# Feed-forward output product: rotation over five PSUM banks, with the matching vector-engine drain and weight-cut placement

A Trainium2 kernel in raw Bass, reviewed for correctness before it was run.

## The reference

~~~python
import jax, jax.numpy as jnp
from jax import lax
import numpy as np
D_MODEL = 1024
BATCH = 1
SEQ = 1024
DEPTH = 2
DEC_BATCH = 8
DEC_SEQ = 16
PAST_LEN = 512
CHUNK = 64
N_LEFT_CHUNKS = 8
BAND_PAST = N_LEFT_CHUNKS * CHUNK
A_HEADS = 8
A_HEAD_DIM = 64
A_WIDTH = A_HEADS * A_HEAD_DIM
MAX_REL = 128
B_WIDTH = D_MODEL - A_WIDTH
CONV_WIDTH = 31
C_HEADS = 8
C_KEY_DIM = 128
C_VAL_DIM = D_MODEL // C_HEADS
C_WIDTH = C_HEADS * C_VAL_DIM
D_FF = ((8 * D_MODEL // 3 + 255) // 256) * 256
N_EVEN = (DEPTH + 1) // 2
N_ODD = DEPTH // 2
EPS = 1e-6
NEG = -1e30
kernel_name = "hybrid_chunk_stream_encoder_step"
def rmsnorm(x, g):
    xf = x.astype(jnp.float32)
    y = xf * lax.rsqrt(jnp.mean(xf * xf, axis=-1, keepdims=True) + EPS)
    return (y * g.astype(jnp.float32)).astype(x.dtype)
def layernorm(x, g, b):
    xf = x.astype(jnp.float32)
    mu = jnp.mean(xf, axis=-1, keepdims=True)
    var = jnp.mean(jnp.square(xf - mu), axis=-1, keepdims=True)
    y = (xf - mu) * lax.rsqrt(var + EPS)
    return (y * g.astype(jnp.float32) + b.astype(jnp.float32)).astype(x.dtype)
def rel_bias_lookup(rel_bias, rel):
    return rel_bias[:, jnp.clip(rel, -MAX_REL, MAX_REL) + MAX_REL].astype(jnp.float32)
def band_attention_prompt(q, k, v, rel_bias):
    Bsz, T, H, Dh = q.shape
    nc = T // CHUNK
    band = BAND_PAST + CHUNK
    kp = jnp.pad(k, ((0, 0), (BAND_PAST, 0), (0, 0), (0, 0)))
    vp = jnp.pad(v, ((0, 0), (BAND_PAST, 0), (0, 0), (0, 0)))
    qc = q.reshape(Bsz, nc, CHUNK, H, Dh).swapaxes(0, 1)
    offs_q = jnp.arange(CHUNK)
    offs_k = jnp.arange(band)
    bias = rel_bias_lookup(rel_bias, offs_q[:, None] + BAND_PAST - offs_k[None, :])
    scale = A_HEAD_DIM ** -0.5
    def one_chunk(args):
        c, qb = args
        start = c * CHUNK
        kb = lax.dynamic_slice_in_dim(kp, start, band, axis=1)
        vb = lax.dynamic_slice_in_dim(vp, start, band, axis=1)
        valid = (start - BAND_PAST + offs_k) >= 0
        s = jnp.einsum('bqhd,bkhd->bhqk', qb, kb).astype(jnp.float32) * scale + bias[None]
        s = jnp.where(valid[None, None, None, :], s, NEG)
        p = jax.nn.softmax(s, axis=-1).astype(vb.dtype)
        return jnp.einsum('bhqk,bkhd->bqhd', p, vb)
    out = lax.map(one_chunk, (jnp.arange(nc), qc))
    return out.swapaxes(0, 1).reshape(Bsz, T, H, Dh)
def band_attention_sample(q, k_new, v_new, k_cache, v_cache, rel_bias):
    W = k_cache.shape[1]
    L = q.shape[1]
    k = jnp.concatenate([k_cache.astype(k_new.dtype), k_new], axis=1)
    v = jnp.concatenate([v_cache.astype(v_new.dtype), v_new], axis=1)
    rel = (W + jnp.arange(L))[:, None] - jnp.arange(W + L)[None, :]
    bias = rel_bias_lookup(rel_bias, rel)
    s = jnp.einsum('bqhd,bkhd->bhqk', q, k).astype(jnp.float32) * (A_HEAD_DIM ** -0.5) + bias[None]
    p = jax.nn.softmax(s, axis=-1).astype(v.dtype)
    return jnp.einsum('bhqk,bkhd->bqhd', p, v)
def conv_module(pre_glu, conv_hist, conv_w, conv_b, ln_g, ln_b):
    a, g = jnp.split(pre_glu, 2, axis=-1)
    u = a * jax.nn.sigmoid(g)
    u_ext = jnp.concatenate([conv_hist.astype(u.dtype), u], axis=1)
    y = lax.conv_general_dilated(u_ext, conv_w[:, None, :].astype(u.dtype), window_strides=(1,),
                                 padding='VALID', dimension_numbers=('NWC', 'WIO', 'NWC'),
                                 feature_group_count=B_WIDTH) + conv_b
    y = jax.nn.silu(layernorm(y, ln_g, ln_b))
    return y, u_ext[:, -(CONV_WIDTH - 1):]
def mixer_ab(h, k_cache, v_cache, conv_hist, w_in, rel_bias, conv_w, conv_b, ln_g, ln_b, w_out):
    Bsz, T, _ = h.shape
    z = h @ w_in
    q = z[..., :A_WIDTH].reshape(Bsz, T, A_HEADS, A_HEAD_DIM)
    k = z[..., A_WIDTH:2 * A_WIDTH].reshape(Bsz, T, A_HEADS, A_HEAD_DIM)
    v = z[..., 2 * A_WIDTH:3 * A_WIDTH].reshape(Bsz, T, A_HEADS, A_HEAD_DIM)
    pre_glu = z[..., 3 * A_WIDTH:]
    if k_cache is None:
        att = band_attention_prompt(q, k, v, rel_bias)
        keep = min(BAND_PAST, T)
        new_k, new_v = k[:, T - keep:], v[:, T - keep:]
        conv_hist = jnp.zeros((Bsz, CONV_WIDTH - 1, B_WIDTH), h.dtype)
    else:
        att = band_attention_sample(q, k, v, k_cache, v_cache, rel_bias)
        new_k, new_v = k, v
    conv_out, new_hist = conv_module(pre_glu, conv_hist, conv_w, conv_b, ln_g, ln_b)
    out = jnp.concatenate([att.reshape(Bsz, T, A_WIDTH), conv_out], axis=-1) @ w_out
    return out, new_k, new_v, new_hist
def hgrn2_chunk(S, q, k, v, logf):
    L = q.shape[1]
    G = jnp.cumsum(logf, axis=1)
    causal = jnp.tril(jnp.ones((L, L), dtype=bool))
    diff = G[:, :, None] - G[:, None, :]
    decay = jnp.exp(jnp.where(causal[None, :, :, None, None], diff, -jnp.inf))
    A = jnp.einsum('bthk,bshk,btshk->bhts', q, k, decay)
    o = jnp.einsum('bhts,bshv->bthv', A, v) + jnp.einsum('bthk,bhkv->bthv', q * jnp.exp(G), S)
    GL = G[:, -1]
    kd = k * jnp.exp(GL[:, None] - G)
    S_new = jnp.exp(GL)[..., None] * S + jnp.einsum('bshk,bshv->bhkv', kd, v)
    return S_new, o
def mixer_c(h, S0, w_in, lb, gn_g, w_out):
    Bsz, T, _ = h.shape
    z = h @ w_in
    qx, fx, ix, gx = jnp.split(z, 4, axis=-1)
    hk = (Bsz, T, C_HEADS, C_KEY_DIM)
    q = qx.reshape(hk).astype(jnp.float32)
    f = lb + (1.0 - lb) * jax.nn.sigmoid(fx.reshape(hk).astype(jnp.float32))
    logf = jnp.log(f)
    k = 1.0 - f
    v = ix.reshape(Bsz, T, C_HEADS, C_VAL_DIM).astype(jnp.float32)
    if S0 is None:
        nc = T // CHUNK
        def to_chunks(a):
            return a.reshape(Bsz, nc, CHUNK, *a.shape[2:]).swapaxes(0, 1)
        def step(S, xs):
            qc, kc, vc, lc = xs
            return hgrn2_chunk(S, qc, kc, vc, lc)
        S_init = jnp.zeros((Bsz, C_HEADS, C_KEY_DIM, C_VAL_DIM), jnp.float32)
        S, o = lax.scan(step, S_init, (to_chunks(q), to_chunks(k), to_chunks(v), to_chunks(logf)))
        o = o.swapaxes(0, 1).reshape(Bsz, T, C_HEADS, C_VAL_DIM)
    else:
        S, o = hgrn2_chunk(S0.astype(jnp.float32), q, k, v, logf)
    o = rmsnorm(o, gn_g).reshape(Bsz, T, C_WIDTH).astype(h.dtype) * jax.nn.silu(gx)
    return o @ w_out, S.astype(h.dtype)
def swiglu(h, w_in, w_out):
    a, b = jnp.split(h @ w_in, 2, axis=-1)
    return (jax.nn.silu(a) * b) @ w_out
def setup_inputs(seed: int = 0) -> dict:
    key = jax.random.key(seed)
    ks = jax.random.split(key, 24)
    f32 = jnp.float32
    nrm = lambda k, shp, s: jax.random.normal(k, shp, f32) * s
    wa = min(BAND_PAST, PAST_LEN)
    return {
        "x_prompt": nrm(ks[0], (BATCH, SEQ, D_MODEL), 1.0),
        "x_sample": nrm(ks[1], (DEC_BATCH, DEC_SEQ, D_MODEL), 1.0),
        "cache_a_k": nrm(ks[2], (N_EVEN, DEC_BATCH, wa, A_HEADS, A_HEAD_DIM), 1.0),
        "cache_a_v": nrm(ks[3], (N_EVEN, DEC_BATCH, wa, A_HEADS, A_HEAD_DIM), 1.0),
        "state_conv": nrm(ks[4], (N_EVEN, DEC_BATCH, CONV_WIDTH - 1, B_WIDTH), 0.5),
        "state_hgrn": nrm(ks[5], (N_ODD, DEC_BATCH, C_HEADS, C_KEY_DIM, C_VAL_DIM), 0.5),
        "attn_norm": 1.0 + nrm(ks[6], (DEPTH, D_MODEL), 0.02),
        "ffn_norm": 1.0 + nrm(ks[7], (DEPTH, D_MODEL), 0.02),
        "final_norm": 1.0 + nrm(ks[8], (D_MODEL,), 0.02),
        "w_in_ab": nrm(ks[9], (N_EVEN, D_MODEL, 3 * A_WIDTH + 2 * B_WIDTH), D_MODEL ** -0.5),
        "rel_bias": nrm(ks[10], (N_EVEN, A_HEADS, 2 * MAX_REL + 1), 0.1),
        "conv_w": nrm(ks[11], (N_EVEN, CONV_WIDTH, B_WIDTH), CONV_WIDTH ** -0.5),
        "conv_b": nrm(ks[12], (N_EVEN, B_WIDTH), 0.02),
        "conv_ln_g": 1.0 + nrm(ks[13], (N_EVEN, B_WIDTH), 0.02),
        "conv_ln_b": nrm(ks[14], (N_EVEN, B_WIDTH), 0.02),
        "w_out_ab": nrm(ks[15], (N_EVEN, D_MODEL, D_MODEL), D_MODEL ** -0.5),
        "w_in_c": nrm(ks[16], (N_ODD, D_MODEL, 4 * C_WIDTH), D_MODEL ** -0.5),
        "lower_bounds": nrm(ks[17], (DEPTH, C_HEADS * C_KEY_DIM), 1.0),
        "c_norm_g": 1.0 + nrm(ks[18], (N_ODD, C_VAL_DIM), 0.02),
        "w_out_c": nrm(ks[19], (N_ODD, C_WIDTH, D_MODEL), C_WIDTH ** -0.5),
        "ffn_w_in": nrm(ks[20], (DEPTH, D_MODEL, 2 * D_FF), D_MODEL ** -0.5),
        "ffn_w_out": nrm(ks[21], (DEPTH, D_FF, D_MODEL), D_FF ** -0.5),
    }
def reference(x_prompt, x_sample, cache_a_k, cache_a_v, state_conv, state_hgrn,
              attn_norm, ffn_norm, final_norm, w_in_ab, rel_bias, conv_w, conv_b,
              conv_ln_g, conv_ln_b, w_out_ab, w_in_c, lower_bounds, c_norm_g, w_out_c,
              ffn_w_in, ffn_w_out):
    lb_all = jnp.cumsum(jax.nn.softmax(lower_bounds.astype(jnp.float32), axis=0), axis=0)
    lb_all = lb_all - lb_all[0]
    yp, ys = x_prompt, x_sample
    akp, avp, cvp, hgp = [], [], [], []
    aks, avs, cvs, hgs = [], [], [], []
    for li in range(DEPTH):
        hp = rmsnorm(yp, attn_norm[li])
        hs = rmsnorm(ys, attn_norm[li])
        if li % 2 == 0:
            e = li // 2
            wts = (w_in_ab[e], rel_bias[e], conv_w[e], conv_b[e], conv_ln_g[e], conv_ln_b[e], w_out_ab[e])
            mp, kp_, vp_, cp_ = mixer_ab(hp, None, None, None, *wts)
            ms, ks_, vs_, cs_ = mixer_ab(hs, cache_a_k[e], cache_a_v[e], state_conv[e], *wts)
            akp.append(kp_); avp.append(vp_); cvp.append(cp_)
            aks.append(ks_); avs.append(vs_); cvs.append(cs_)
        else:
            o = li // 2
            lb = lb_all[li].reshape(C_HEADS, C_KEY_DIM)
            mp, sp_ = mixer_c(hp, None, w_in_c[o], lb, c_norm_g[o], w_out_c[o])
            ms, ss_ = mixer_c(hs, state_hgrn[o], w_in_c[o], lb, c_norm_g[o], w_out_c[o])
            hgp.append(sp_); hgs.append(ss_)
        yp = yp + mp
        ys = ys + ms
        yp = yp + swiglu(rmsnorm(yp, ffn_norm[li]), ffn_w_in[li], ffn_w_out[li])
        ys = ys + swiglu(rmsnorm(ys, ffn_norm[li]), ffn_w_in[li], ffn_w_out[li])
    y_prompt = rmsnorm(yp, final_norm)
    y_sample = rmsnorm(ys, final_norm)
    return (y_prompt, y_sample,
            jnp.stack(akp), jnp.stack(avp), jnp.stack(cvp), jnp.stack(hgp),
            jnp.stack(aks), jnp.stack(avs), jnp.stack(cvs), jnp.stack(hgs))
_drawn_inputs = setup_inputs
def setup_inputs(seed=0):
    import zlib
    import numpy as np
    out = dict(_drawn_inputs(seed))
    spreads = {}
    factors = {'final_norm': 8.944,
     'rel_bias': 6.801,
     'conv_ln_g': 3.891,
     'conv_ln_b': 3.675,
     'c_norm_g': 21.923,
     'ffn_norm': 3.581}
    for name, (base, spread) in spreads.items():
        noise = np.random.default_rng([zlib.crc32(name.encode()), seed]).standard_normal(out[name].shape)
        drawn = base * np.exp(spread * noise) if base else spread * noise
        out[name] = __import__('jax').numpy.asarray(drawn.astype(out[name].dtype))
    for name, factor in factors.items():
        out[name] = (out[name] * factor).astype(out[name].dtype)
    return out
~~~

## The kernel before

This version passed the check below.

Parts that the change does not touch are left out, as marked.

~~~python
import numpy as np
from contextlib import ExitStack
import concourse.bass as bass
from concourse import mybir
F32 = mybir.dt.float32
F32R = mybir.dt.float32r
I32 = mybir.dt.int32
U8 = mybir.dt.uint8
ALU = mybir.AluOpType
ACT = mybir.ActivationFunctionType
AX = mybir.AxisListType
P = 128
D = 1024
KT = D // P
SEQ = 1024
NB = 8
NS = 16
TOK = SEQ + NB * NS
NT = TOK // P
PT_TILES = SEQ // P
TH = 384
N3 = TOK // TH
TPT = TH // P
AH, AD = 8, 64
AW = AH * AD
AB = AW // P
CACHE = 512
CW = 31
HIST = CW - 1
CH = 8
FF = 2816
FJ = FF // P
NCH = FJ // 2
EPS = 1e-6
NEG = -1e30
LEVELS = 7
SLEVELS = 4
SMALL = dict(cw=(0, AB * CW), cb=(124, AB), lg=(128, AB), lb=(132, AB), gain=(136, 5 * KT),
             low=(176, 2 * CH), gn=(192, 1))
NSMALL = 193
# ... lines 41 to 63 left out
def encoder(nc, x_t, w_ab, w_oab, w_c, w_oc, w_fi, w_fo, small_d, rel_d, kc_d, vc_d, hist_d, state_d,
            y_o, k_o, v_o, cvp_o, cvs_o, hgp_o, hgs_o):
    with ExitStack() as ctx:
        sb = lambda name, shape, dt=F32: ctx.enter_context(nc.sbuf_tensor(name, shape, dt))
        sem = lambda name: ctx.enter_context(nc.semaphore(name))
        X = sb("X", [P, KT, TOK])
        HAH = sb("HAH", [P, AB, TOK], F32R)
        HAL = sb("HAL", [P, AB, TOK], F32R)
        with nc.sbuf_tensor("CACHES", [P, KT * TOK], F32) as CACHES:
            pass
        HBH = sb("HBH", [P, AB, TOK], F32R)
        HBL = sb("HBL", [P, AB, TOK], F32R)
        WR = sb("WR", [P, 3, D])
        WH = sb("WH", [P, 3, D], F32R)
        WL = sb("WL", [P, 3, D], F32R)
# ... lines 79 to 94 left out
        with ExitStack() as c2:
            s2 = lambda name, shape, dt=F32: c2.enter_context(nc.sbuf_tensor(name, shape, dt))
# ... lines 97 to 99 left out
            SQ = s2("SQ", [P, KT, TH])
            DG = s2("DG", [P, TPT, P])
        with ExitStack() as c2:
            s2 = lambda name, shape, dt=F32: c2.enter_context(nc.sbuf_tensor(name, shape, dt))
            VTOK = s2("VTOK", [P, NT, AW])
            Y = s2("Y", [P, AB, TOK])
            with ExitStack() as c3:
                s3 = lambda name, shape, dt=F32: c3.enter_context(nc.sbuf_tensor(name, shape, dt))
                EV = s3("EV", [P, N3, TH])
                UP = s3("UP", [P, HIST + SEQ])
                US = s3("US", [P, AB, NB, HIST + NS])
                CO = s3("CO", [P, AB, HIST])
            BT = s2("BT", [P, AH, 2 * P])
            with ExitStack() as c3:
                s3 = lambda name, shape, dt=F32: c3.enter_context(nc.sbuf_tensor(name, shape, dt))
                LSQ = s3("LSQ", [P, AB, TH])
                LDG = s3("LDG", [P, TPT, P])
            PR = s2("PR", [P, 2, 5 * P])
            PRT = s2("PRT", [P, 2, 5 * P])
            OS = s2("OS", [P, AW])
            BS = s2("BS", [P, P + NS])
        with ExitStack() as c2:
            s2 = lambda name, shape, dt=F32: c2.enter_context(nc.sbuf_tensor(name, shape, dt))
            UH = s2("UH", [P, 2, 2, TOK], F32R)
            UL = s2("UL", [P, 2, 2, TOK], F32R)
            SG = s2("SG", [P, N3, TH])
            UF = s2("UF", [P, N3, TH])
        with ExitStack() as c2:
            s2 = lambda name, shape, dt=F32: c2.enter_context(nc.sbuf_tensor(name, shape, dt))
            FG = s2("FG", [P, 2, TOK])
            QC = s2("QC", [P, 2, TOK])
            VC = s2("VC", [P, 2, NT, P])
            KC = s2("KC", [P, TOK])
            AM = s2("AM", [P, NT, P])
            TA = s2("TA", [P, TOK // 2])
            TB = s2("TB", [P, TOK // 4])
            TS = s2("TS", [P, 2 * NB])
            KD = s2("KD", [P, NT, P])
            VT = s2("VT", [P, N3, TH])
            S0 = s2("S0", [P, NB, P])
            SS = s2("SS", [P, PT_TILES, P])
            VM = s2("VM", [P, 2, P])
        PS = ctx.enter_context(nc.psum_tensor("PS", [P, 8, 512], F32))
        PSF = PS[:, :, :].rearrange("p b n -> p (b n)")
        xd = nc.dram_tensor("x_spill", [P, KT * TOK], F32).ap()
        padded = nc.dram_tensor("rel_padded", [AH, 512], F32)
        skewed = nc.dram_tensor("rel_skewed", [P, AH, 512], F32)
        KCA = CACHES[:, 0:4096].rearrange("p (s f n) -> p s f n", s=2, f=AB)
        VCA = CACHES[:, 4096:8192].rearrange("p (s f n) -> p s f n", s=2, f=AB)
        QB = CACHES[:, 8192:9216].rearrange("p (s f n) -> p s f n", s=2, f=AB)
        QT = lambda b: X[:, b, :]
        KTT = lambda b: X[:, AB + b, :]
# ... lines 152 to 200 left out
        s_yc = sem("s_yc")
        s_x = sem("s_x")
        s_xo = sem("s_xo")
        s_xr = [sem(f"s_xr{i}") for i in range(2)]
        s_sp = sem("s_sp")
# ... lines 206 to 209 left out
        s_uh = sem("s_uh")
        s_ul = sem("s_ul")
        s_cf = {k: sem(f"s_cf_{k}") for k in "fqvg"}
        s_cg = {k: sem(f"s_cg_{k}") for k in "fqvg"}
# ... lines 214 to 270 left out
        def sync_program(sp):
            T = Tally()
# ... lines 273 to 313 left out
            def head(h, first=False):
                for slot, m in ((0, 8), (1, 0), (2, 16), (1, 24)):
                    weights(sp, T, slot, w_c[h + m, :, :])
                    if first and m == 16:
                        sp.wait_ge(s_x, XC_START)
                        sp.dma_start(xd, X[:, :, :].rearrange("p k t -> p (k t)")).then_inc(s_sp, 16)
            head(0, True)
# ... lines 321 to 340 left out
        N_CONST = 4 + 5 * LEVELS
        X_AB = N3 * KT
        XC_START = X_AB + NCH * KT * N3
        X_C = XC_START + N3 * KT
        X_END = X_C + NCH * KT * N3
        H_AB = 2 * N3
        H_ABO = H_AB + N3
        H_F0 = H_ABO + 2 * N3
        H_C = H_F0 + 2 * N3
        H_CO = H_C + 2 * N3
        H_F1 = H_CO + 2 * N3
        HF_END = 11 * N3
# ... lines 353 to 414 left out
        def cut_hi(act, T, slot, after=None):
# ... lines 416 to 419 left out
            act.activation(WH[:, slot, :], WR[:, slot, :], ACT.Copy).then_inc(s_hi, 1)
        def cut_lo(dve, T, slot):
            T.add("hi")
            need(dve, s_hi, T("hi"))
# ... lines 424 to 432 left out
                nc.tensor.matmul(out, wh, hh(k, third(n)), start=(k == 0), stop=False)
                nc.tensor.matmul(out, wh, hl(k, third(n)), start=False, stop=False)
                mm = nc.tensor.matmul(out, wl, hh(k, third(n)), start=False, stop=(k == KT - 1))
            return mm
        def norm_act(act, T, x_done, cut=None, final=False):
            def squares(n):
                if x_done is None:
                    act.wait_ge(s_in[n], 16)
                else:
                    act.wait_ge(s_x, x_done(n))
                need(act, s_ms, T("ms"))
                for half in range(2):
                    ks = slice(half * AB, (half + 1) * AB)
                    act.activation(SQ[:, ks, :], X[:, ks, third(n)], ACT.Square).then_inc(s_sq, 1)
                T.add("ms")
            def root(n):
                act.wait_ge(s_ms, T("ms"))
                act.activation(rt[:, 3 * n:3 * n + 3], PS[:, n, TH:TH + TPT], ACT.Sqrt,
                               bias=eps[:, 0:1], scale=1.0 / D).then_inc(s_rt, 1)
            def hi(n):
                if final:
                    return
                hf = HF1 if n % 2 else HF0
                for half, out in ((0, HAH), (1, HBH)):
                    T.add("hf")
                    act.wait_ge(s_hf, T("hf"))
                    act.activation(out[:, :, third(n)], hf[:, half * AB:(half + 1) * AB, :], ACT.Copy).then_inc(s_hhi, 1)
            squares(0)
            root(0)
            squares(1)
            hi(0)
            if cut:
                cut()
            root(1)
            squares(2)
            hi(1)
            root(2)
            hi(2)
        def rms_sums(pe, T, n):
            T.add("ps")
            pe.wait_ge(s_ps, T("ps"))
            for tt in range(TPT):
                mm = nc.tensor.matmul(PS[:, n, TH + tt:TH + tt + 1], SQ[:, 0, tile(tt)], ones[:, 0:1], start=True, stop=True)
            mm.then_inc(s_ms, 1)
        def rms_cast(pe, T, n):
            T.add("dg")
            pe.wait_ge(s_dg, T("dg"))
            nc.tensor.matmul(PS[:, n, 0:TH], ones[:, :], DG[:, :, :].rearrange("p a b -> p (a b)"),
                             start=True, stop=True).then_inc(s_rb, 1)
        def norm_pe(pe, T, begun=False, final=False):
            if not begun:
                rms_sums(pe, T, 0)
                rms_cast(pe, T, 0)
            rms_sums(pe, T, 1)
            rms_cast(pe, T, 1)
            if final:
                rms_sums(pe, T, 2)
                rms_cast(pe, T, 2)
        def normed(pe, T, base):
            def ready(n):
                if n == 1:
                    rms_sums(pe, T, 2)
                    rms_cast(pe, T, 2)
                pe.wait_ge(s_hlo, base + 2 * (n + 1))
            return ready
        def fold(dve, T, sq, blocks, thirds):
            T.add("sq", thirds)
            dve.wait_ge(s_sq, T("sq"))
            while blocks > 1:
                blocks //= 2
                ins = dve.tensor_tensor(sq[:, 0:blocks, :], sq[:, 0:blocks, :], sq[:, blocks:2 * blocks, :], ALU.add)
                if blocks > 1:
                    link(dve, T, ins)
            ins.then_inc(s_ps, 1)
        def rms_fold(dve, T):
            fold(dve, T, SQ, KT, 2)
            T.add("sq", 4)
        def rms_diag(dve, T, n):
            T.add("rt")
            dve.wait_ge(s_rt, T("rt"))
            need(dve, s_rb, T("rb"))
            link(dve, T, dve.reciprocal(ri[:, 3 * n:3 * n + 3], rt[:, 3 * n:3 * n + 3]))
            dve.tensor_tensor(DG[:, :, :], ident[:, :].unsqueeze(1).to_broadcast([P, TPT, P]),
                              ri[:, 3 * n:3 * n + 3].unsqueeze(2).to_broadcast([P, TPT, P]),
                              ALU.mult).then_inc(s_dg, 1)
        def rms_scale(dve, T, n, gain, final):
            T.add("rb")
            dve.wait_ge(s_rb, T("rb"))
            hf = HF1 if n % 2 else HF0
            for k in range(KT):
                out = X[:, k, third(n)] if final else hf[:, k, :]
                ins = dve.scalar_tensor_tensor(out=out, in0=X[:, k, third(n)], scalar=sm("gain", gain * KT + k),
                                               in1=PS[:, n, 0:TH], op0=ALU.mult, op1=ALU.mult)
                if k % AB == AB - 1:
                    ins.then_inc(s_hf, 1)
        def rms_lo(dve, T, n):
            hf = HF1 if n % 2 else HF0
            for half, hi, lo in ((0, HAH, HAL), (1, HBH, HBL)):
                T.add("hhi")
                dve.wait_ge(s_hhi, T("hhi"))
                dve.tensor_tensor(lo[:, :, third(n)], hf[:, half * AB:(half + 1) * AB, :],
                                  hi[:, :, third(n)].bitcast(F32), ALU.subtract).then_inc(s_hlo, 1)
                T.add("hlo")
        def norm_dve(dve, T, gain, begun=False, cut=None, final=False):
            if not begun:
                rms_fold(dve, T)
                rms_diag(dve, T, 0)
                rms_scale(dve, T, 0, gain, final)
            if not final:
                rms_lo(dve, T, 0)
            if cut:
                cut()
            rms_diag(dve, T, 1)
            rms_scale(dve, T, 1, gain, final)
            if not final:
                rms_lo(dve, T, 1)
            rms_diag(dve, T, 2)
            if not final:
                dve.wait_ge(s_hlo, T("hlo") - 2)
            rms_scale(dve, T, 2, gain, final)
            if not final:
                rms_lo(dve, T, 2)
        def link(dve, T, ins):
            T.add("dc")
            ins.then_inc(s_dc, 1)
            dve.wait_ge(s_dc, T("dc"))
        def proj_pe(pe, T, ready):
            def block(m, first):
                slot = m
                have(pe, T, slot)
                for n in range(N3):
                    if first and m == 0:
                        ready(n)
                    if not first:
                        need(pe, s_x, T("x") - 2 * N3 + 1)
                    T.add("x")
                    product(PS[:, 3 * m + n, 0:TH], slot, n).then_inc(s_xo, 1)
            block(0, True)
            block(1, True)
            with pe.Fori(0, KT // 2 - 1) as i:
                T.enter(i, w0=1, w1=1, x=2 * N3)
                block(0, False)
                block(1, False)
                T.leave(KT // 2 - 1)
        def proj_act(act, T):
            def block(m, first):
                cut_hi(act, T, 1 - m, None if first and m == 0 else (s_xo, T("x")))
                T.add("x", N3)
            block(0, True)
            block(1, True)
            with act.Fori(0, KT // 2 - 1) as i:
                T.enter(i, w0=1, w1=1, x=2 * N3)
                block(0, False)
                block(1, False)
                T.leave(KT // 2 - 1)
        def proj_dve(dve, T, reloaded):
            def block(m, blk, first):
                cut_lo(dve, T, 1 - m)
                if first and m == 0:
                    dve.wait_ge(s_xr[0], 16 * reloaded)
                if not first:
                    pass
                for n in range(N3):
                    T.add("x")
                    need(dve, s_xo, T("x"))
                    xs = X[:, blk, third(n)]
                    dve.tensor_tensor(xs, xs, PS[:, 3 * m + n, 0:TH], ALU.add).then_inc(s_x, 1)
            block(0, 0, True)
            block(1, 1, True)
            dve.wait_ge(s_xr[1], 16 * reloaded)
            with dve.Fori(0, KT // 2 - 1) as i:
                T.enter(i, x=2 * N3, hi=2)
                block(0, i * 2 + 2, False)
                block(1, i * 2 + 3, False)
                T.leave(KT // 2 - 1)
        def last_output():
            for n in range(N3):
                for m in range(KT):
                    yield n, m, PS[:, 3 + (n * KT + m) % 5, 0:TH]
        def ffn_pe(pe, T, ready):
            def w_in(first):
                sa, sb_ = ((0, 2), (1, 1)) if first else ((0, 2), (1, 0))
                for j in range(2):
                    have(pe, T, sa[j])
                    for n in range(N3):
                        if first and j == 0:
                            ready(n)
                        need(pe, s_si, T("fj") - 2)
                        T.add("fj")
                        product(PS[:, n, 0:TH], sa[j], n).then_inc(s_fa, 1)
                    have(pe, T, sb_[j])
                    for n in range(N3):
                        need(pe, s_u, T("fb") - 2)
                        T.add("fb")
                        product(PS[:, 3 + n, 0:TH], sb_[j], n).then_inc(s_fb, 1)
            def out_product(m, n, out, par, slots):
                T.add("x")
                for kk in range(2):
                    wh, wl = WH[:, slots[kk], tile(m)], WL[:, slots[kk], tile(m)]
                    uh, ul = UH[:, par, kk, third(n)], UL[:, par, kk, third(n)]
                    nc.tensor.matmul(out, wh, uh, start=(kk == 0), stop=False)
                    nc.tensor.matmul(out, wh, ul, start=False, stop=False)
                    mm = nc.tensor.matmul(out, wl, uh, start=False, stop=(kk == 1))
                mm.then_inc(s_xo, 1)
            def w_out(par):
                for slot in (1, 2):
                    have(pe, T, slot)
                T.add("u", 2 * N3)
                for m in range(KT):
                    for n in range(N3):
                        if m == 0:
                            need(pe, s_ul, T("u") - (N3 - 1) + n)
                        need(pe, s_x, T("x") - 1)
                        out_product(m, n, PS[:, 6 + (m * N3 + n) % 2, 0:TH], par, (1, 2))
            w_in(True)
            with pe.Fori(0, NCH // 2) as i:
                T.enter(i, w0=4, w1=4, w2=4, fj=4 * N3, fb=4 * N3, u=4 * N3, x=2 * KT * N3)
                w_in(False)
                w_out(0)
                w_in(False)
                w_out(1)
                T.leave(NCH // 2)
            for slot in (0, 1):
                have(pe, T, slot)
            T.add("u", 2 * N3)
            for n, m, out in last_output():
                if m == 0:
                    need(pe, s_ul, T("u") - (N3 - 1) + n)
                if (n, m) == (1, 7):
                    rms_sums(pe, T, 0)
                if (n, m) == (2, 1):
                    rms_cast(pe, T, 0)
                need(pe, s_x, T("x") - 4)
                out_product(m, n, out, 0, (0, 1))
        def ffn_act(act, T):
            def w_in(par, first=False):
                for j in range(2):
                    if j == 0:
                        cut_hi(act, T, 1, (s_xo, T("x")))
                    elif first:
                        cut_hi(act, T, 1, (s_fb, T("u")))
                    else:
                        cut_hi(act, T, 0, (s_fa, T("fj")))
                    for n in range(N3):
                        T.add("fj")
                        need(act, s_fa, T("fj"))
                        need(act, s_u, T("fj") - N3)
                        act.activation(SG[:, n, :], PS[:, n, 0:TH], ACT.Silu).then_inc(s_si, 1)
                    if j == 0:
                        cut_hi(act, T, 2, (s_xo, T("x")))
                    elif first:
                        cut_hi(act, T, 0, (s_fa, T("fj")))
                    else:
                        cut_hi(act, T, 1, (s_fb, T("u")))
                        cut_hi(act, T, 2, (s_fa, T("fj")))
                    for n in range(N3):
                        T.add("u")
                        need(act, s_u, T("u"))
                        need(act, s_xo, T("x"))
                        act.activation(UH[:, par, j, third(n)], UF[:, n, :], ACT.Copy).then_inc(s_uh, 1)
            def w_out():
                cut_hi(act, T, 0, (s_fb, T("u")))
                T.add("x", KT * N3)
            w_in(0, True)
            with act.Fori(0, NCH // 2) as i:
                T.enter(i, w0=4, w1=4, w2=4, fj=4 * N3, u=4 * N3, x=2 * KT * N3)
                w_in(1)
                w_out()
                w_in(0)
                w_out()
                T.leave(NCH // 2)
            cut_hi(act, T, 1, (s_xo, T("x")))
            T.add("x", KT * N3)
        def ffn_dve(dve, T, gain, final):
            def w_in(par, first=False):
                for j in range(2):
                    cut_lo(dve, T, 1 if j == 0 or first else 0)
                    if j == 0:
                        cut_lo(dve, T, 2)
                    elif first:
                        cut_lo(dve, T, 0)
                    else:
                        cut_lo(dve, T, 1)
                        cut_lo(dve, T, 2)
                    for n in range(N3):
                        T.add("u")
                        need(dve, s_si, T("u"))
                        need(dve, s_fb, T("u"))
                        need(dve, s_uh, T("u") - N3)
                        need(dve, s_ul, T("u") - N3)
                        dve.tensor_tensor(UF[:, n, :], SG[:, n, :], PS[:, 3 + n, 0:TH], ALU.mult).then_inc(s_u, 1)
                        if n:
                            lo(par, j, n - 1, T("u") - 1)
                    lo(par, j, N3 - 1, T("u"))
            def lo(par, j, n, count):
                need(dve, s_uh, count)
                dve.tensor_tensor(UL[:, par, j, third(n)], UF[:, n, :],
                                  UH[:, par, j, third(n)].bitcast(F32), ALU.subtract).then_inc(s_ul, 1)
            def w_out():
                cut_lo(dve, T, 0)
                for m in range(KT):
                    for n in range(N3):
                        i = m * N3 + n
                        T.add("x")
                        need(dve, s_xo, T("x"))
                        xs = X[:, m, third(n)]
                        dve.tensor_tensor(xs, xs, PS[:, 6 + i % 2, 0:TH], ALU.add).then_inc(s_x, 1)
            w_in(0, True)
            with dve.Fori(0, NCH // 2) as i:
                T.enter(i, hi=12, u=4 * N3, x=2 * KT * N3)
                w_in(1)
                w_out()
                w_in(0)
                w_out()
                T.leave(NCH // 2)
            cut_lo(dve, T, 1)
            for n, m, out in last_output():
                if (n, m) == (1, 4):
                    rms_fold(dve, T)
                if (n, m) == (2, 0):
                    rms_diag(dve, T, 0)
                if (n, m) == (2, 2):
                    rms_scale(dve, T, 0, gain, final)
                T.add("x")
                need(dve, s_xo, T("x"))
                xs = X[:, m, third(n)]
                dve.tensor_tensor(xs, xs, out, ALU.add).then_inc(s_x, 1)
        def ab_pe(pe, T):
            def step(ready=None):
                for name, slot, bank, prev, sem_prev in (
                        ("g", 0, 0, "v", s_got["v"]), ("a", 1, 3, "k", s_got["k"]), ("q", 2, 0, "g", s_got["g"]),
                        ("k", 0, 3, "a", s_got["a"]), ("v", 1, 0, "q", s_got["q"])):
                    have(pe, T, slot)
                    for n in range(N3):
                        if ready and name == "g":
                            ready(n)
                        need(pe, sem_prev, T(prev) - 2 + n)
                        product(PS[:, bank + n, 0:TH], slot, n).then_inc(s_full[name], 1)
                        if name == "v" and n:
                            turn(n - 1)
                    T.add(name, N3)
                turn(N3 - 1)
                T.add("vt", N3)
            def turn(n):
                j3 = T("vt")
                need(pe, s_got["v"], j3 + n + 1)
                need(pe, s_got["vt"], j3 + (0, -1, 1)[n])
                for tt in range(TPT):
                    mm = nc.tensor.transpose(PS[:, 6 + n % 2, tile(tt)], EV[:, n, tile(tt)], ident[:, :])
                mm.then_inc(s_full["vt"], 1)
            step(normed(pe, T, 0))
            with pe.Fori(0, AB - 1) as i:
                T.enter(i, w0=2, w1=2, w2=1, g=N3, a=N3, q=N3, k=N3, v=N3, vt=N3)
                step()
                T.leave(AB - 1)
        def ab_act(act, T):
            def step(j, first):
                three = T("j3")
                wait = lambda k: None if first else (s_full[k], three)
                here = lambda k: (s_full[k], three + N3)
                cut_hi(act, T, 1, wait("v"))
                for n in range(N3):
                    need(act, s_full["g"], three + n + 1)
                    need(act, s_full["vt"], three - 2 + n)
                    act.activation(EV[:, n, :], PS[:, n, 0:TH], ACT.Sigmoid).then_inc(s_got["g"], 1)
                cut_hi(act, T, 2, wait("q"))
                cut_hi(act, T, 0, here("g"))
                for n in range(N3):
                    need(act, s_full["q"], three + n + 1)
                    act.activation(X[:, j, third(n)], PS[:, n, 0:TH], ACT.Copy, scale=AD ** -0.5).then_inc(s_got["q"], 1)
                cut_hi(act, T, 1, here("a"))
                for n in range(N3):
                    need(act, s_full["k"], three + n + 1)
                    act.activation(X[:, j + AB, third(n)], PS[:, 3 + n, 0:TH], ACT.Copy).then_inc(s_got["k"], 1)
                cut_hi(act, T, 0, here("k"))
                for n in range(N3):
                    need(act, s_full["v"], three + n + 1)
                    need(act, s_got["a"], three + n + 1)
                    act.activation(EV[:, n, :], PS[:, n, 0:TH], ACT.Copy).then_inc(s_got["v"], 1)
                T.add("j3", N3)
            step(0, True)
            with act.Fori(0, AB - 1) as i:
                T.enter(i, w0=2, w1=2, w2=1, j3=N3)
                step(i + 1, False)
                T.leave(AB - 1)
        def ab_dve(dve, T):
            def conv(j, a, b):
                for t in range(a, b):
                    for part in range(2):
                        if part == 0:
                            src, out = UP[:, t:t + SEQ], Y[:, j, 0:SEQ]
                        else:
                            src = US[:, j, :, t:t + NS]
                            out = Y[:, j, SEQ:TOK].rearrange("p (b s) -> p b s", b=NB)
                        w = sm("cw", j * CW + t)
                        if t == 0:
                            ins = dve.tensor_scalar(out, src, w, sm("cb", j), ALU.mult, ALU.add)
                        else:
                            need(dve, s_cv, T("cv") - 1)
                            ins = dve.scalar_tensor_tensor(out=out, in0=src, scalar=w, in1=out, op0=ALU.mult, op1=ALU.add)
                        ins.then_inc(s_cv, 1)
                        T.add("cv")
            def step(j):
                three = T("j3")
                cut_lo(dve, T, 1)
                cut_lo(dve, T, 2)
                need(dve, s_co, T("co"))
                need(dve, s_cv, T("cv"))
                for n in range(N3):
                    need(dve, s_full["a"], three + n + 1)
                    need(dve, s_got["g"], three + n + 1)
                    w = TH if n < N3 - 1 else SEQ - (N3 - 1) * TH
                    ins = dve.tensor_tensor(UP[:, HIST + n * TH:HIST + n * TH + w], EV[:, n, 0:w], PS[:, 3 + n, 0:w], ALU.mult)
                    if n == N3 - 1:
                        dve.wait_ge(s_hist, 16)
                        bs = lambda ap: ap.rearrange("p (b s) -> p b s", b=NB)
                        ins = dve.tensor_tensor(US[:, j, :, HIST:HIST + NS], bs(EV[:, n, w:TH]), bs(PS[:, 3 + n, w:TH]), ALU.mult)
                    ins.then_inc(s_got["a"], 1)
                need(dve, s_got["a"], three + N3)
                dve.tensor_copy(CO[:, j, :], UP[:, SEQ:SEQ + HIST]).then_inc(s_co, 1)
                T.add("co")
                conv(j, 0, 5)
                cut_lo(dve, T, 0)
                conv(j, 5, 14)
                cut_lo(dve, T, 1)
                conv(j, 14, 22)
                cut_lo(dve, T, 0)
                for n in range(N3):
                    need(dve, s_full["vt"], three + n + 1)
                    dve.tensor_copy(VTOK[:, 3 * n:3 * n + 3, bass.ds(j * P, P)],
                                    PS[:, 6 + n % 2, 0:TH].rearrange("p (a b) -> p a b", b=P)).then_inc(s_got["vt"], 1)
                    conv(j, 22 + 3 * n, 25 + 3 * n)
                T.add("j3", N3)
            dve.memset(UP[:, 0:HIST], 0.0).then_inc(s_dc, 1)
            T.add("dc")
            dve.wait_ge(s_dc, T("dc"))
            step(0)
            with dve.Fori(0, AB - 1) as i:
                T.enter(i, hi=5, j3=N3, co=1, cv=2 * CW)
                step(i + 1)
                T.leave(AB - 1)
        def ln_pe(pe, T):
            pe.wait_ge(s_got["v"], N3 * AB)
            pe.wait_ge(s_got["q"], N3 * AB)
            for j in range(AB):
                pe.wait_ge(s_cv, 2 * CW * (j + 1))
                for n in range(N3):
                    mm = nc.tensor.matmul(PS[:, n, 0:TH], ones[:, :], Y[:, j, third(n)], start=(j == 0), stop=(j == AB - 1))
                    if j == AB - 1:
                        mm.then_inc(s_ms, 1)
            for k in ("a", "k", "vt"):
                pe.wait_ge(s_got[k], N3 * AB)
            for n in range(N3):
                T.add("ps", 1)
                pe.wait_ge(s_ps, T("ps"))
                for tt in range(TPT):
                    mm = nc.tensor.matmul(PS[:, 7, 3 * n + tt:3 * n + tt + 1], LSQ[:, 0, tile(tt)], ones[:, 0:1],
                                          start=True, stop=True)
                mm.then_inc(s_ms, 1)
                T.add("dg")
                pe.wait_ge(s_dg, T("dg"))
                nc.tensor.matmul(PS[:, 4 + n, 0:TH], ones[:, :], LDG[:, :, :].rearrange("p a b -> p (a b)"), start=True, stop=True).then_inc(s_rb, 1)
        def ln_dve(dve, T):
            dve.wait_ge(s_full["v"], N3 * AB)
            for b in range(2):
                dve.memset(QB[:, b, :, :], 0.0).then_inc(s_bias, 1)
            dve.memset(late[:, :], 0.0).then_inc(s_bias, 1)
            dve.memset(minus[:, :], NEG).then_inc(s_bias, 1)
            dve.wait_ge(s_bias, 4)
            dve.memset(late[:, 64:P], 1.0).then_inc(s_bias, 1)
            dve.wait_ge(s_ms, T_MS + N3)
            for n in range(N3):
                for j in range(AB):
                    y = Y[:, j, third(n)]
                    ins = dve.scalar_tensor_tensor(out=y, in0=PS[:, n, 0:TH], scalar=-1.0 / AW, in1=y, op0=ALU.mult, op1=ALU.add)
                ins.then_inc(s_yc, 1)
            def diag(n):
                T.add("rt")
                dve.wait_ge(s_rt, T("rt"))
                dve.wait_ge(s_rb, T("rb"))
                link(dve, T, dve.reciprocal(ri[:, 3 * n:3 * n + 3], rt[:, 3 * n:3 * n + 3]))
                dve.tensor_tensor(LDG[:, :, :], ident[:, :].unsqueeze(1).to_broadcast([P, TPT, P]),
# ... lines 915 to 942 left out
        ITEMS = NB + PT_TILES * AH
# ... lines 944 to 1163 left out
        C_ORDER = [(k, n) for k in "fqvg" for n in range(N3)]
        C_SLOT = dict(f=0, q=1, v=2, g=1)
        C_LAST = {(k, n): C_ORDER[i - 2] for i, (k, n) in enumerate(C_ORDER)}
# ... lines 1167 to 1376 left out
        def c_dve(dve, T):
# ... lines 1378 to 1465 left out
            def step(pp, hp, h):
                if hp is not None:
                    start(hp, h - 1)
                for i, (k, n) in enumerate(C_ORDER):
                    if pp is not None and n == 0:
                        cut_lo(dve, T, {"f": 1, "q": 2, "v": 1, "g": 0}[k])
                    if hp is not None:
                        if i <= LEVELS:
# ... lines 1474 to 1514 left out
        T_MS = N3
# ... lines 1516 to 1523 left out
        def _(pe):
            T = Tally()
# ... lines 1526 to 1543 left out
        def _(act):
            T = Tally()
# ... lines 1546 to 1556 left out
            ffn_act(act, T)
            norm_act(act, T, lambda n: XC_START - KT * (N3 - 1 - n), lambda: cut_hi(act, T, 0, (s_xo, T("x"))))
            act.wait_ge(s_hlo, H_C - 2)
            c_act(act, T)
# ... lines 1561 to 1569 left out
        def _(dve):
            T = Tally()
# ... lines 1572 to 1585 left out
            link(dve, T, dve.tensor_scalar(low[:, 5, :], low[:, 4, :], -1.0, 1.0, ALU.mult, ALU.add))
            norm_dve(dve, T, 0, cut=lambda: cut_lo(dve, T, 0))
            ab_dve(dve, T)
            ln_dve(dve, T)
# ... lines 1590 to 1592 left out
            ffn_dve(dve, T, 1, False)
            norm_dve(dve, T, 1, begun=True, cut=lambda: cut_lo(dve, T, 0))
            c_dve(dve, T)
            cut_o_dve(dve, T)
# ... lines 1597 to 1600 left out
def kernel(x_prompt, x_sample, cache_a_k, cache_a_v, state_conv, state_hgrn, attn_norm, ffn_norm, final_norm,
# ... lines 1602 to 1632 left out
    args = [nc.dram_tensor(k + "_in", v.shape, F32, kind="ExternalInput").ap() for k, v in ins.items()]
    args += [nc.dram_tensor(k + "_out", s, F32, kind="ExternalOutput").ap() for k, s in outs.items()]
# ... lines 1635 to 1647 left out
~~~

## The change

The output product of each feed-forward chunk used to alternate between PSUM banks 6 and 7, so the tensor engine could run at most two outputs ahead of the vector engine's adds into `X`. The change rotates it over banks 3 to 7 through a shared generator `output()`, loosening the wait to `T("x") - 4`, as the closing `last_output` pass already does. Because banks 3 to 5 also hold the gate-partner products of `w_in`, the tensor engine now waits for all earlier adds before the first of those products. The vector engine's cut of slot 0 moves behind the first three adds, so that the drain starts sooner.

~~~diff
--- before.py
+++ after.py
@@ -604,8 +604,12 @@
                 T.enter(i, x=2 * N3, hi=2)
                 block(0, i * 2 + 2, False)
                 block(1, i * 2 + 3, False)
                 T.leave(KT // 2 - 1)
+        def output():
+            for m in range(KT):
+                for n in range(N3):
+                    yield m, n, PS[:, 3 + (m * N3 + n) % 5, 0:TH]
         def last_output():
             for n in range(N3):
                 for m in range(KT):
                     yield n, m, PS[:, 3 + (n * KT + m) % 5, 0:TH]
@@ -620,8 +624,10 @@
                         need(pe, s_si, T("fj") - 2)
                         T.add("fj")
                         product(PS[:, n, 0:TH], sa[j], n).then_inc(s_fa, 1)
                     have(pe, T, sb_[j])
+                    if j == 0:
+                        need(pe, s_x, T("x"))
                     for n in range(N3):
                         need(pe, s_u, T("fb") - 2)
                         T.add("fb")
                         product(PS[:, 3 + n, 0:TH], sb_[j], n).then_inc(s_fb, 1)
@@ -637,14 +643,13 @@
             def w_out(par):
                 for slot in (1, 2):
                     have(pe, T, slot)
                 T.add("u", 2 * N3)
-                for m in range(KT):
-                    for n in range(N3):
-                        if m == 0:
-                            need(pe, s_ul, T("u") - (N3 - 1) + n)
-                        need(pe, s_x, T("x") - 1)
-                        out_product(m, n, PS[:, 6 + (m * N3 + n) % 2, 0:TH], par, (1, 2))
+                for m, n, out in output():
+                    if m == 0:
+                        need(pe, s_ul, T("u") - (N3 - 1) + n)
+                    need(pe, s_x, T("x") - 4)
+                    out_product(m, n, out, par, (1, 2))
             w_in(True)
             with pe.Fori(0, NCH // 2) as i:
                 T.enter(i, w0=4, w1=4, w2=4, fj=4 * N3, fb=4 * N3, u=4 * N3, x=2 * KT * N3)
                 w_in(False)
@@ -728,16 +733,15 @@
                 need(dve, s_uh, count)
                 dve.tensor_tensor(UL[:, par, j, third(n)], UF[:, n, :],
                                   UH[:, par, j, third(n)].bitcast(F32), ALU.subtract).then_inc(s_ul, 1)
             def w_out():
-                cut_lo(dve, T, 0)
-                for m in range(KT):
-                    for n in range(N3):
-                        i = m * N3 + n
-                        T.add("x")
-                        need(dve, s_xo, T("x"))
-                        xs = X[:, m, third(n)]
-                        dve.tensor_tensor(xs, xs, PS[:, 6 + i % 2, 0:TH], ALU.add).then_inc(s_x, 1)
+                for m, n, out in output():
+                    if (m, n) == (1, 0):
+                        cut_lo(dve, T, 0)
+                    T.add("x")
+                    need(dve, s_xo, T("x"))
+                    xs = X[:, m, third(n)]
+                    dve.tensor_tensor(xs, xs, out, ALU.add).then_inc(s_x, 1)
             w_in(0, True)
             with dve.Fori(0, NCH // 2) as i:
                 T.enter(i, hi=12, u=4 * N3, x=2 * KT * N3)
                 w_in(1)
~~~

## The check

The check is the build for the chip, then a run in the instruction-level simulator with its race detector on. The run must end, and the outputs must be finite and agree with the reference within bounds. The ways it can end:

A. it passes
B. a data race: two accesses to the same memory (SBUF, PSUM or DRAM) that nothing orders, a PSUM bank conflict among them
C. a semaphore race: a wait that different increments can meet, or an increment or clear that is not ordered with a wait and can change what the wait sees
D. deadlock or hang: instructions wait on each other for ever, whether the build finds the cycle, the simulator stops, or the run times out
E. NaN or inf turns up in an output or on the way
F. wrong values: finite, but they differ from the reference by more than the check allows
G. a read of memory that was never written or still holds another tile's data, or an access out of bounds
H. the build refuses the kernel: no space, an operand or instruction that the hardware rules do not allow, or a check of the builder such as low-precision accumulation
I. the chip stops the program with an error

## The review, before the run

**Banks 3 to 5 now have two users inside each trip.** One is `product(PS[:, 3 + n, 0:TH], sb_[j], n)` in `w_in`, read by the vector engine in `UF = SG * PS[:, 3 + n]` (`s_u`). The other is `out_product`, read by the adds into `X` (`s_x`). Both hand-overs need an order.

**From output product to `w_in`: closed.** `need(pe, s_x, T("x"))` before the `j == 0` partner product waits for every add of the previous `w_out`. In `w_in(True)` it waits for the adds of the preceding projection, which already happen. It cannot form a cycle, because those adds need only `s_xo` and the slot 0 cut.

**From `w_in` to output product: doubtful.** The loop is software-pipelined: `w_in` of chunk c+1 runs first, then `w_out` of chunk c. Number the first pass:
- `w_in(True)` gives `fb` 1..6. `w_in(False)` gives 7..12.
- The `j = 1` products of the second chunk are 10, 11 and 12, in banks 3, 4 and 5. Their last waits are `need(pe, s_u, T("fb") - 2)`, that is 7, 8 and 9. These only show that the `j = 0` contents were read.
- `w_out(0)` then sets `T("u")` to 6. Its wait on `s_ul` asks for 4, 5 and 6, all from the first chunk.
- `need(pe, s_x, T("x") - 4)` for outputs 0 to 4 asks only for adds of earlier phases. Output 5 is the first to need an add of this `w_out`.
- `have(pe, T, slot)` for slots 1 and 2 follows the vector engine's `cut_lo(1)` and `cut_lo(2)`. In the `j == 1` branch these stand before the three `UF` multiplies.

So outputs 0, 1 and 2 write banks 3, 4 and 5 with `start=True` while multiplies 10, 11 and 12 may not have read them. No shown wait asks for `s_u` of 10, 11 or 12. Before the change, banks 6 and 7 made this wait unnecessary.

The same pattern occurs at both `w_out` calls of all five trips, in both layers. By rough timing the multiplies probably finish first: two more thirds of product, or two output products, lie in between. The values could then be right, but program timing is not an order. The Trainium skill's PSUM page says the hardware does not arbitrate a tensor-engine write against a vector read in one bank and quadrant.

**`last_output` does not share the fault.** No later `w_in` lies between its last chunk's multiplies and the final `w_out(1)`. The adds of that `w_out` follow the multiplies on the vector engine, and `s_x` is waited for.

**Seam from `w_out(1)` to `last_output`.** 24 mod 5 is 4, so the rotation restarts out of phase. Output 0 uses bank 3, last used by output 20, while `T("x") - 4` covers only outputs 0 to 19. `have` for slot 1 should close it, because that `cut_lo(dve, T, 1)` follows all adds on the vector engine.

**Inside one `w_out`.** Output i waits for i - 4 adds, so outputs 0 to i - 5 are drained. That matches the five-bank rotation.

**Moved `cut_lo(dve, T, 0)`.** The order of `hi` counts is unchanged, and `hi=12` per trip still holds. The scalar engine cuts slot 0 after `s_fb`, so the old slot 0 reader is finished. The tensor engine needs slot 0 only after this `w_out`: at the next `w_in` or, after the last trip, in `last_output`. The three adds ahead of it need only `s_xo`, so there is no deadlock.

**Counts.** The `x` count is 24 per `w_out` on the tensor and vector engines, 48 per trip, matching `x=2 * KT * N3`. Both engines take (m, n) from the same generator, so bank and `X` third agree.

**Shapes and numerics.** Each output is 384 fp32 columns, inside one bank. `start=(kk == 0)` restarts each group. No dtype changes.

The least trusted place is `out_product(m, n, out, par, (1, 2))` at m = 0, for want of a wait on `s_u` up to `T("fb")`.

A 0.10, B 0.83, C 0.01, D 0.02, E 0.005, F 0.02, G 0.005, H 0.005, I 0.005

Forecast: B

## The result

The version failed with a data race.

~~~text
PsumBankConflict: PSUM bank conflict (core 0): PE WRITE(PS) and the earlier DVE READ(PS) both use PSUM bank 3, partitions 0-31, and nothing orders them: the earlier instruction is DVE instruction #907 and engine PE is only synchronized with DVE instructions through #906. Two engines may not access one 2048-byte PSUM bank within the same 32-partition quadrant at the same time, reads included and whether or not their bytes overlap (here partitions 0-127 on DVE and 0-127 on PE): the bank is one single-ported RAM per partition and the hardware does not arbitrate. On trn2 the NEFF runs to completion and NRT reports TRAINIUM_NC_ERROR_TYPE_PSUM_COLLISION (NRT_EXEC_COMPLETED_WITH_ERR, code 1004), a colliding read can return corrupted data and a colliding Activation or DVE write is mostly dropped; measured for every pairing of a PE write, an Activation read or write and a DVE read or write in one block, clean across quadrants and across banks. Order the two with a semaphore wait, or put them on different banks. (neuron-cc's scheduler fences such pairs, in a pass concourse does not run; Tile serializes the accesses to each PSUM bank.)
Prior Instruction I-13083 : DVE TensorTensor wait:S[s_ul]>=R[DVE_tmp_13032] out=[dt.float32@UF_set:[[1152, 128], [1, 384]]] in=[dt.float32@SG_set:[[1152, 128], [1, 384]], dt.float32@PS_set+1536:[[4096, 128], [1, 384]]] op=AluOpType.mult  update:S[s_u]++1
Current Instruction I-3817 :  PE Matmult wait:S[s_x]>=R[PE_tmp_3814] out=[dt.float32@PS_set+1536:[[4096, 128], [1, 384]]] in=[dt.float32r@UH_set:[[4608, 128], [1, 384]], dt.float32r@WH_set+1024:[[3072, 128], [1, 128]]] start_tensor_calc=True stop_tensor_calc=False tile_size=(128, 128) tile_position=(0, 0) 
~~~

## The repair

A later version passed the same check. Against the failing version:

~~~diff
--- before.py
+++ after.py
@@ -602,23 +602,23 @@
             dve.wait_ge(s_xr[1], 16 * reloaded)
             with dve.Fori(0, KT // 2 - 1) as i:
                 T.enter(i, x=2 * N3, hi=2)
                 block(0, i * 2 + 2, False)
                 block(1, i * 2 + 3, False)
                 T.leave(KT // 2 - 1)
         def output():
             for m in range(KT):
                 for n in range(N3):
-                    yield m, n, PS[:, 3 + (m * N3 + n) % 5, 0:TH]
+                    yield m, n, PS[:, 3 + (m * N3 + n + 3) % 5, 0:TH]
         def last_output():
             for n in range(N3):
                 for m in range(KT):
-                    yield n, m, PS[:, 3 + (n * KT + m) % 5, 0:TH]
+                    yield n, m, PS[:, 3 + (KT * N3 + n * KT + m + 3) % 5, 0:TH]
         def ffn_pe(pe, T, ready):
             def w_in(first):
                 sa, sb_ = ((0, 2), (1, 1)) if first else ((0, 2), (1, 0))
                 for j in range(2):
                     have(pe, T, sa[j])
                     for n in range(N3):
                         if first and j == 0:
                             ready(n)
                         need(pe, s_si, T("fj") - 2)
@@ -638,21 +638,22 @@
                     uh, ul = UH[:, par, kk, third(n)], UL[:, par, kk, third(n)]
                     nc.tensor.matmul(out, wh, uh, start=(kk == 0), stop=False)
                     nc.tensor.matmul(out, wh, ul, start=False, stop=False)
                     mm = nc.tensor.matmul(out, wl, uh, start=False, stop=(kk == 1))
                 mm.then_inc(s_xo, 1)
             def w_out(par):
                 for slot in (1, 2):
                     have(pe, T, slot)
                 T.add("u", 2 * N3)
+                need(pe, s_ul, T("u"))
                 for m, n, out in output():
-                    if m == 0:
-                        need(pe, s_ul, T("u") - (N3 - 1) + n)
+                    if 2 <= m * N3 + n < 5:
+                        need(pe, s_u, T("fb") - 4 + m * N3 + n)
                     need(pe, s_x, T("x") - 4)
                     out_product(m, n, out, par, (1, 2))
             w_in(True)
             with pe.Fori(0, NCH // 2) as i:
                 T.enter(i, w0=4, w1=4, w2=4, fj=4 * N3, fb=4 * N3, u=4 * N3, x=2 * KT * N3)
                 w_in(False)
                 w_out(0)
                 w_in(False)
                 w_out(1)
~~~

## Which parts matter

Each of these was run through the same check:

- only the part of the repair at lines 611 to 611 (from `yield m, n, PS[:, 3 + (m * N3 + n) % 5, 0:TH]`) of the failing version: failed with a data race, as before
- only the part of the repair at lines 615 to 615 (from `yield n, m, PS[:, 3 + (n * KT + m) % 5, 0:TH]`) of the failing version: failed with a data race, as before
- only the part of the repair at lines 647 to 649 (from `for m, n, out in output():`) of the failing version: failed with a data race, as before
- the repair without its part at lines 611 to 611 (from `yield m, n, PS[:, 3 + (m * N3 + n) % 5, 0:TH]`) of the failing version: failed with a data race, as before
- the repair without its part at lines 615 to 615 (from `yield n, m, PS[:, 3 + (n * KT + m) % 5, 0:TH]`) of the failing version: passed the check
- the repair without its part at lines 647 to 649 (from `for m, n, out in output():`) of the failing version: failed with a data race, as before

## Why

**The instructions.** The PE instruction reads `UH_set` at offset 0 and `WH_set+1024`, with `start_tensor_calc=True`. That is `par` 0, `kk` 0, third 0, slot 1, m = 0: the first matmul of output 0 in `w_out(0)`. It writes `PS_set+1536`, which is bank 3. `last_output` is excluded, because its first stationary operand comes from slot 0.

The earlier DVE instruction is the n = 0 multiply `UF[:, n, :], SG[:, n, :], PS[:, 3 + n, 0:TH]`, which also uses bank 3. It must be the `j == 1` multiply of the `w_in` just before. The `j == 0` reading is already covered by `need(pe, s_u, T("fb") - 2)`, which the tensor engine passes before the second partner product.

**The missing order.** The first pass through the loop gives these numbers. At `w_out(0)`, `T("fb")` is 12, and the partner products 10, 11 and 12 lie in banks 3, 4 and 5.
- Their own waits asked `s_u` for 7, 8 and 9.
- The `s_ul` waits ask for 4 to 6, which belong to the previous chunk.
- `need(pe, s_x, T("x") - 4)` asks only for adds of an earlier phase until output 5.
- `have` for slots 1 and 2 reaches back to `cut_lo(dve, T, 1)` and `cut_lo(dve, T, 2)`. On the vector engine these come directly before the `j == 1` multiplies.

This fits "only synchronized with DVE instructions through #906", with #907 as the multiply. That #906 is the slot 2 cut is an inference, since the body of `have` and the instruction list are not printed.

`PS[:, 3 + (m * N3 + n) % 5, 0:TH]` put outputs 0, 1 and 2 into banks 3, 4 and 5 with no wait on `s_u`. The old banks 6 and 7 had needed none.

**The repair.** Two parts work together.
- `(m * N3 + n + 3) % 5` sends outputs 0 and 1 to banks 6 and 7, and outputs 2, 3 and 4 to banks 3, 4 and 5.
- `need(pe, s_u, T("fb") - 4 + m * N3 + n)` then asks for `T("fb") - 2`, `- 1` and `- 0`. In the first pass these are 10, 11 and 12, exactly the multiplies that read those banks.

This cures the race, because each write now waits for the completed read. It also keeps two outputs that need no such wait.

The runs agree. The rotation alone leaves outputs 2 to 4 unordered and fails. The wait alone leaves outputs 0 and 1 in banks 3 and 4 with no `s_u` wait, and it fails. The repair without its `last_output` line passes, so that line has no part in the fault. It only carries the rotation on without a jump.

`need(pe, s_ul, T("u"))` arrived in the same tested part as the `s_u` wait. It asks for 6 in the first pass, still the previous chunk, so by the arithmetic it does not order the bank. It was not run apart.

A smaller form would keep the failing rotation and add `need(pe, s_u, T("fb") - 2 + n)` at m = 0. By the same counting it orders banks 3, 4 and 5. Not run.

**Not settled.** The message does not name the trip or the layer. Whether banks 4 and 5 would also be reported is not shown, because the run stopped at bank 3.

## On a chip

The Trainium skill's page "PSUM — Partial Sum Buffer" says a tensor-engine write and a vector-engine read that meet in one bank and quadrant raise a collision error (status 1004), and that the read may return wrong data. Nothing in the failing code keeps the two apart, so harm on a chip depends on timing. The simulator's message puts the read earlier, so it shows a missing order and not an actual overlap.

## The review in hindsight

The review was right in cause, place and letter. The deciding step was to go through the waits in front of outputs 0 to 2 and put numbers to them: `s_ul` asks for 4 to 6, `s_x` asks for adds of earlier phases, and `have` reaches only the cuts before the multiplies. That left "No shown wait asks for `s_u` of 10, 11 or 12", and the tool reported multiply n = 0 in bank 3 against the first output product.

It rightly refused to let timing close the matter: "program timing is not an order". The message calls the read the earlier one and still reports it.

Its view of the seam also fits the runs. It wrote that "`have` for slot 1 should close it", and the repair without its `last_output` line passed, although the rotation then still restarts out of phase.

## What to carry to other kernels

When a rotation is widened onto PSUM banks that another phase uses, list for each bank the last reader of the other phase and find the wait that names that reader's count, or the count of a later compute instruction on its engine, in both directions. Here the hand-over into `w_in` got a wait and the hand-over out of it did not. In a software-pipelined loop, check which chunk a wait counts: the `s_ul` wait stood in the right place but belonged to the previous chunk. A changed bank order and a wait fitted to it must be tested together, since either one alone still raced here.
